# Strassen FFN trunk: first FFN weight operands split ahead of time and kept in DRAM, operand sums moved from GpSimd to VectorE, norm delays retuned

A Trainium2 kernel in Tile, reviewed for correctness before it was run.

## The reference

~~~python
import jax, jax.numpy as jnp
from jax import lax
import numpy as np
D_MODEL = 1024
BATCH = 1
SEQ = 1024
DEPTH = 2
N_MIXERS = 2
HG_HEADS = 8
HG_DK = D_MODEL // HG_HEADS
HG_DV = D_MODEL // HG_HEADS
HG_KDIM = HG_HEADS * HG_DK
HG_VDIM = HG_HEADS * HG_DV
HG_CHUNK = 64
N_HGRN = (DEPTH + 1) // 2
LRU_WIDTH = D_MODEL
LRU_BLOCKS = 4
LRU_BW = LRU_WIDTH // LRU_BLOCKS
CONV_WIDTH = 4
LRU_C = 8.0
N_LRU = DEPTH // 2
D_FF = ((8 * D_MODEL // 3 + 255) // 256) * 256
EPS = 1e-6
kernel_name = "hgrn2_rglru_interleaved_trunk"
def rmsnorm(x, w):
    xf = x.astype(jnp.float32)
    y = xf * lax.rsqrt(jnp.mean(xf * xf, axis=-1, keepdims=True) + EPS) * w.astype(jnp.float32)
    return y.astype(x.dtype)
def hgrn2_mixer(h, w_in, lb, norm_w, w_out):
    B, S, _ = h.shape
    C = HG_CHUNK
    nc = S // C
    proj = h @ w_in
    q, fl, v, g = jnp.split(proj, [HG_KDIM, 2 * HG_KDIM, 2 * HG_KDIM + HG_VDIM], axis=-1)
    q = jax.nn.silu(q.astype(jnp.float32))
    fl = fl.astype(jnp.float32)
    lbv = lb.astype(jnp.float32)
    log_f = jnp.logaddexp(jnp.log(lbv), jnp.log1p(-lbv) + jax.nn.log_sigmoid(fl))
    k = (1.0 - lbv) * jax.nn.sigmoid(-fl)
    def to_chunks(t, d):
        return t.reshape(B, nc, C, HG_HEADS, d).transpose(1, 0, 3, 2, 4)
    qc = to_chunks(q, HG_DK)
    kc = to_chunks(k, HG_DK)
    vc = to_chunks(v.astype(jnp.float32), HG_DV)
    bc = jnp.cumsum(to_chunks(log_f, HG_DK), axis=3)
    causal = jnp.tril(jnp.ones((C, C), dtype=bool))[:, :, None]
    def step(state, inp):
        qb, kb, vb, bb = inp
        rel = bb[:, :, :, None, :] - bb[:, :, None, :, :]
        decay = jnp.exp(jnp.where(causal, rel, -jnp.inf))
        scores = jnp.einsum('bhtk,bhtsk,bhsk->bhts', qb, decay, kb)
        o = jnp.einsum('bhts,bhsv->bhtv', scores, vb) + jnp.einsum('bhtk,bhkv->bhtv', qb * jnp.exp(bb), state)
        b_last = bb[:, :, -1, :]
        state = jnp.exp(b_last)[..., None] * state + jnp.einsum(
            'bhsk,bhsv->bhkv', kb * jnp.exp(b_last[:, :, None, :] - bb), vb)
        return state, o
    s0 = jnp.zeros((B, HG_HEADS, HG_DK, HG_DV), jnp.float32)
    _, oc = lax.scan(step, s0, (qc, kc, vc, bc))
    o = oc.transpose(1, 0, 3, 2, 4).reshape(B, S, HG_HEADS, HG_DV)
    o = o * lax.rsqrt(jnp.mean(o * o, axis=-1, keepdims=True) + EPS) * norm_w.astype(jnp.float32)
    o = o.reshape(B, S, HG_VDIM) * jax.nn.silu(g.astype(jnp.float32))
    return o.astype(h.dtype) @ w_out
def rglru_mixer(h, w_in, conv_w, conv_b, wa, ba, wx, bx, lam, w_out):
    B, S, _ = h.shape
    proj = h @ w_in
    y, u = jnp.split(proj, [LRU_WIDTH], axis=-1)
    y = jax.nn.gelu(y.astype(jnp.float32))
    u = u.astype(jnp.float32)
    u_pad = jnp.pad(u, ((0, 0), (CONV_WIDTH - 1, 0), (0, 0)))
    cw = conv_w.astype(jnp.float32)
    uc = conv_b.astype(jnp.float32)
    for tap in range(CONV_WIDTH):
        uc = uc + u_pad[:, tap:tap + S, :] * cw[tap]
    ub = uc.reshape(B, S, LRU_BLOCKS, LRU_BW)
    r = jax.nn.sigmoid(jnp.einsum('bsnc,ncd->bsnd', ub, wa.astype(jnp.float32)).reshape(B, S, LRU_WIDTH)
                       + ba.astype(jnp.float32))
    ig = jax.nn.sigmoid(jnp.einsum('bsnc,ncd->bsnd', ub, wx.astype(jnp.float32)).reshape(B, S, LRU_WIDTH)
                        + bx.astype(jnp.float32))
    log_a = -LRU_C * r * jax.nn.softplus(-lam.astype(jnp.float32))
    a = jnp.exp(log_a)
    b_in = jnp.sqrt(-jnp.expm1(2.0 * log_a)) * (ig * uc)
    def combine(left, right):
        a1, b1 = left
        a2, b2 = right
        return a1 * a2, a2 * b1 + b2
    _, hs = lax.associative_scan(combine, (a, b_in), axis=1)
    return (hs * y).astype(h.dtype) @ w_out
def swiglu(h, w_in, w_out):
    gate, up = jnp.split(h @ w_in, [D_FF], axis=-1)
    return (jax.nn.silu(gate) * up) @ w_out
def setup_inputs(seed: int = 0) -> dict:
    key = jax.random.key(seed)
    ks = jax.random.split(key, 24)
    f32 = jnp.float32
    D = D_MODEL
    def nrm(k, shape, fan_in):
        return jax.random.normal(k, shape, f32) * (fan_in ** -0.5)
    x = jax.random.normal(ks[0], (BATCH, SEQ, D), f32)
    norm_mix = 1.0 + 0.02 * jax.random.normal(ks[1], (DEPTH, D), f32)
    norm_ffn = 1.0 + 0.02 * jax.random.normal(ks[2], (DEPTH, D), f32)
    norm_final = 1.0 + 0.02 * jax.random.normal(ks[3], (D,), f32)
    hgrn_w_in = nrm(ks[4], (N_HGRN, D, 2 * HG_KDIM + 2 * HG_VDIM), D)
    hgrn_lb = 0.1 * jax.random.normal(ks[5], (N_HGRN + 1, HG_KDIM), f32)
    hgrn_norm = 1.0 + 0.02 * jax.random.normal(ks[6], (N_HGRN, HG_DV), f32)
    hgrn_w_out = nrm(ks[7], (N_HGRN, HG_VDIM, D), HG_VDIM)
    lru_w_in = nrm(ks[8], (N_LRU, D, 2 * LRU_WIDTH), D)
    lru_conv_w = nrm(ks[9], (N_LRU, CONV_WIDTH, LRU_WIDTH), CONV_WIDTH)
    lru_conv_b = 0.01 * jax.random.normal(ks[10], (N_LRU, LRU_WIDTH), f32)
    lru_wa = nrm(ks[11], (N_LRU, LRU_BLOCKS, LRU_BW, LRU_BW), LRU_BW)
    lru_ba = 0.01 * jax.random.normal(ks[12], (N_LRU, LRU_WIDTH), f32)
    lru_wx = nrm(ks[13], (N_LRU, LRU_BLOCKS, LRU_BW, LRU_BW), LRU_BW)
    lru_bx = 0.01 * jax.random.normal(ks[14], (N_LRU, LRU_WIDTH), f32)
    a0 = jax.random.uniform(ks[15], (N_LRU, LRU_WIDTH), f32, 0.9, 0.999)
    s = a0 ** (1.0 / LRU_C)
    lru_lambda = jnp.log(s) - jnp.log1p(-s)
    lru_w_out = nrm(ks[16], (N_LRU, LRU_WIDTH, D), LRU_WIDTH)
    ffn_w_in = nrm(ks[17], (DEPTH, D, 2 * D_FF), D)
    ffn_w_out = nrm(ks[18], (DEPTH, D_FF, D), D_FF)
    return {"x": x, "norm_mix": norm_mix, "norm_ffn": norm_ffn, "norm_final": norm_final,
            "hgrn_w_in": hgrn_w_in, "hgrn_lb": hgrn_lb, "hgrn_norm": hgrn_norm, "hgrn_w_out": hgrn_w_out,
            "lru_w_in": lru_w_in, "lru_conv_w": lru_conv_w, "lru_conv_b": lru_conv_b,
            "lru_wa": lru_wa, "lru_ba": lru_ba, "lru_wx": lru_wx, "lru_bx": lru_bx,
            "lru_lambda": lru_lambda, "lru_w_out": lru_w_out,
            "ffn_w_in": ffn_w_in, "ffn_w_out": ffn_w_out}
def reference(x, norm_mix, norm_ffn, norm_final, hgrn_w_in, hgrn_lb, hgrn_norm, hgrn_w_out,
              lru_w_in, lru_conv_w, lru_conv_b, lru_wa, lru_ba, lru_wx, lru_bx, lru_lambda, lru_w_out,
              ffn_w_in, ffn_w_out):
    lb_all = jnp.cumsum(jax.nn.softmax(hgrn_lb.astype(jnp.float32), axis=0), axis=0)
    for l in range(DEPTH):
        j = l // N_MIXERS
        hn = rmsnorm(x, norm_mix[l])
        if l % N_MIXERS == 0:
            mix = hgrn2_mixer(hn, hgrn_w_in[j], lb_all[j], hgrn_norm[j], hgrn_w_out[j])
        else:
            mix = rglru_mixer(hn, lru_w_in[j], lru_conv_w[j], lru_conv_b[j], lru_wa[j], lru_ba[j],
                              lru_wx[j], lru_bx[j], lru_lambda[j], lru_w_out[j])
        x = x + mix
        x = x + swiglu(rmsnorm(x, norm_ffn[l]), ffn_w_in[l], ffn_w_out[l])
    return rmsnorm(x, norm_final)
_drawn_inputs = setup_inputs
def setup_inputs(seed=0):
    import zlib
    import numpy as np
    out = dict(_drawn_inputs(seed))
    spreads = {}
    factors = {'norm_ffn': 2.933,
     'norm_final': 27.164,
     'hgrn_lb': 6.736,
     'hgrn_norm': 4.136,
     'lru_ba': 200.0,
     'lru_bx': 64.0,
     'lru_conv_b': 8.0,
     'lru_wa': 3.044}
    for name, (base, spread) in spreads.items():
        noise = np.random.default_rng([zlib.crc32(name.encode()), seed]).standard_normal(out[name].shape)
        drawn = base * np.exp(spread * noise) if base else spread * noise
        out[name] = __import__('jax').numpy.asarray(drawn.astype(out[name].dtype))
    for name, factor in factors.items():
        out[name] = (out[name] * factor).astype(out[name].dtype)
    return out
~~~

## The kernel before

This version passed the check below.

Parts that the change does not touch are left out, as marked.

~~~python
import math
from contextlib import ExitStack
import concourse.bass as bass
import concourse.tile as tile
from concourse import mybir
from concourse.masks import make_identity
from concourse._compat import with_exitstack
F32 = mybir.dt.float32
F32R = mybir.dt.float32r
I32 = mybir.dt.int32
U8 = mybir.dt.uint8
AF = mybir.ActivationFunctionType
ALU = mybir.AluOpType
P = 128
H = 512
EPS = 1e-6
GELU_C = 0.7978845608028654
N_ST, N_OUT = 7000.0, 1500.0
N_T = 1000.0
BLO = "010"
DELAY = {
    "n10": (12000.0, 8000.0),
    "n11": (34000.0, 4000.0),
    "n20": (7000.0, 3000.0),
    "n21": (7000.0, 3000.0),
    "n30": (12000.0, 8000.0),
    "n31": (34000.0, 4000.0),
}
TAILS = (1, 3)
GRP = 4
LASTO = ((0, 0), None, (1, 0), None, (0, 1), (1, 1))
G_PL = 5500.0
LATE = 1
LASTC = 2
N_F, N_G = 2000.0, 2000.0
XC = 8, 0
Q1, Q2, Q3, Q4 = 4000.0, 600.0, 9000.0, 4
W_AT = (4, 6)
AHEAD = 3
NBT = 1
BT = ("F", "slab")
WL = "01000"
G_LV, G_PK, G_PU, G_PO, LAG = 1300.0, 1000.0, 1500.0, 5500.0, 1000.0
@with_exitstack
def tile_trunk(
    ctx: ExitStack,
    tc: tile.TileContext,
    x: bass.AP,
    norm_mix: bass.AP,
    norm_ffn: bass.AP,
    norm_final: bass.AP,
    hgrn_w_in: bass.AP,
    hgrn_lb: bass.AP,
    hgrn_norm: bass.AP,
    hgrn_w_out: bass.AP,
    lru_w_in: bass.AP,
    lru_conv_w: bass.AP,
# ... lines 58 to 63 left out
    lru_w_out: bass.AP,
    ffn_w_in: bass.AP,
    ffn_w_out: bass.AP,
    out: bass.AP,
):
    nc = tc.nc
    _, S, D = x.shape
    KT = D // P
    NHALF = S // H
    CPH = H // P
    DFF = ffn_w_out.shape[1]
    NH = hgrn_w_in.shape[2] // (4 * P)
    NB = lru_wa.shape[1]
    cp = ctx.enter_context(tc.tile_pool(name="const", bufs=1))
    sp = ctx.enter_context(tc.tile_pool(name="work", bufs=2))
    ps = ctx.enter_context(tc.tile_pool(name="psum", bufs=8, space=bass.MemoryType.PSUM))
    dp = ctx.enter_context(tc.tile_pool(name="spill", bufs=1, space=bass.MemoryType.DRAM))
    keep = tc.keep_in_program_order
    fix = [True]
    def ordered(f):
        def g(*args, **kwargs):
            ins = f(*args, **kwargs)
            return keep(ins) if fix[0] else ins
        return g
    tt = ordered(nc.vector.tensor_tensor)
# ... lines 89 to 91 left out
    act = ordered(nc.scalar.activation)
    dma = ordered(nc.sync.dma_start)
    mm = nc.tensor.matmul
    BUFS = {"slab": 57, "x": 16, "raw": 6, "whi": 6, "wlo": 6, "F": 1}
    def t2k(tag, name, dtype=F32):
        return sp.tile([P, H], dtype, tag=tag, name=name, bufs=BUFS.get(tag, 2))
    def slab(name, dtype=F32):
        return t2k("slab", name, dtype)
    def psb(name):
        return ps.tile([P, H], F32, tag="p", name=name, bufs=8)
    def pe(ins):
        return keep(ins)
    ident = cp.tile([P, P], F32, name="ident")
    make_identity(nc, ident[:])
    ones = cp.tile([P, P], F32, name="ones")
    nc.vector.memset(ones[:], 1.0)
    identi = cp.tile([P, P], U8, name="identi")
    nc.vector.tensor_copy(identi[:], ident[:])
    masks = {}
    def make_mask(m):
# ... lines 112 to 126 left out
        mi = cp.tile([P, P], U8, name=f"mask{m}")
# ... lines 128 to 130 left out
    xd = {(d, half): dp.tile([P, H], F32, name=f"xd{d}_{half}") for half in range(NHALF) for d in range(KT)}
# ... lines 132 to 160 left out
    def factors_x(half):
        st = sp.tile([P, CPH], F32, tag="st0", name=f"st0_{half}")
        sq = sq0[half][:].rearrange("p (c f) -> p c f", f=P)
        keep(nc.vector.tensor_reduce(st[:], sq, mybir.AxisListType.X, ALU.add))
        rs = cp.tile([P, CPH], F32, name=f"rsx{half}")
        vcopy(rs[:], rsqrt(f"n0{half}", st[:], 1.0 / D, CPH))
        return rs[:]
    def split(name, src, tag="slab", lo_engine=None, kept=False):
        hi = t2k({"slab": "slab", "w": "whi"}[tag], f"hi_{name}", F32R)
        lo = t2k({"slab": "slab", "w": "wlo"}[tag], f"lo_{name}", F32R)
# ... lines 171 to 174 left out
        return hi, lo
    def halves(name, src, lo_engine=None):
        hi, lo = slab(f"hi_{name}", F32R), slab(f"lo_{name}", F32R)
        act(hi[:], src, AF.Copy)
        sub = (lo_engine or nc.vector).tensor_tensor
        return (hi, lo), lambda: keep(sub(lo[:], src, hi[:], ALU.subtract))
    def load(name, src, tag="raw"):
        raw = t2k(tag, f"raw_{name}")
        w = raw[:]
# ... lines 184 to 186 left out
        return raw[:]
    def w_cols(name, w, c0, tag="w", lo_engine=None):
        src = w[:, c0 : c0 + P].rearrange("(k p) f -> p k f", p=P)
        raws = [load(f"{name}_{j}", src[:, 4 * j : 4 * j + 4, :]) for j in range(KT // 4)]
# ... lines 191 to 194 left out
        return res
    def w_row(name, w, r, lo_engine=None, tag="w"):
        raws = [load(f"{name}_{j}", w[r : r + P, j * H : (j + 1) * H]) for j in range(D // H)]
        res = []
# ... lines 199 to 221 left out
    def finish(c):
        while c in jobs:
            step(c)
    def gemm(pt, ops, first=True, last=True, skip=False, ns=648):
        n = len(ops)
        for i, ((wh, wl), (xh, xl)) in enumerate(ops):
# ... lines 228 to 232 left out
    def rsqrt(name, src, scale, n):
        m = sp.tile([P, n], F32, tag="rs_m", name=f"rm_{name}")
        ts(m[:], src, scale, EPS, ALU.mult, ALU.add)
        yi = sp.tile([P, n], I32, tag="rs_i", name=f"ri_{name}")
        ts(yi[:], m[:].bitcast(I32), -0.5, 1597463007.0, ALU.mult, ALU.add)
        y = yi[:].bitcast(F32)
        for it in range(3):
            a = sp.tile([P, n], F32, tag="rs_a", name=f"ra_{name}_{it}")
            yn = sp.tile([P, n], F32, tag="rs_y", name=f"ry_{name}_{it}")
# ... lines 242 to 258 left out
    def row_scale(name, rs, n_bc):
        dg = sp.tile([P, CPH, P], F32, tag="slab", name=f"dg_{name}", bufs=BUFS["slab"])
# ... lines 261 to 272 left out
    def norm_half(name, wname, wi, half):
# ... lines 274 to 277 left out
        for d in range(KT):
            h = slab(f"hf_{nm}_{d}")
            stt(h[:], half_of(d, half), pc(wname, wi * KT + d), bc[:], ALU.mult, ALU.mult)
            hi, lo = split(f"hn_{nm}_{d}", h[:], lo_engine=nc.gpsimd if d % 2 else None)
            hn[half].append((hi[:], lo[:]))
            yield 0.0
    sops = {}
    rowf, rowjobs = {}, {}
    def row_factor(half):
# ... lines 287 to 294 left out
    def norm_strassen(name, wname, wi, half):
# ... lines 296 to 298 left out
            h = slab(f"hs_{nm}_{d}")
            act(h[:], half_of(d, half), AF.Copy, scale=pc(wname, wi * KT + d))
            return h
        def stats():
            rowjobs[half] = start(row_factors(nm, half))
            step(rowjobs[half])
            for d in range(KT):
                put_away(d, half)
        if half == 0:
            rowf.clear()
            sops["f"] = []
            for d in range(KT):
                h = scaled(d)
                sops["f"].append(h)
                key = "11" if d < K2 else "21"
                sops.setdefault(key, []).append(split(f"b_{nm}_{d}", h[:], lo_engine=nc.gpsimd))
            stats()
            return
            yield
        b11, b21 = sops["f"][:K2], sops["f"][K2:]
        b12, b22 = [], []
        pool = lambda *args: keep(nc.gpsimd.tensor_tensor(*args))
        def part(key, j, src, on_pool=False):
            r, low = halves(f"{key}_{nm}_{j}", src[:], nc.gpsimd if on_pool else None)
            def end():
                low()
                sops.setdefault(key, []).append(r)
            return end
        def step_t1(j):
            b12.append(scaled(j))
            pool(b11[j][:], b12[j][:], b11[j][:], ALU.subtract)
            return part("t1", j, b11[j])
        def step_22(j):
            b22.append(scaled(K2 + j))
            return part("22", j, b22[j])
        def step_t2(j):
            keep(tt(b11[j][:], b22[j][:], b11[j][:], ALU.subtract))
            pool(b12[j][:], b22[j][:], b12[j][:], ALU.subtract)
            return part("t2", j, b11[j])
        def step_t3(j):
            if j == 0:
                stats()
            return part("t3", j, b12[j])
        def step_t4(j):
            pool(b21[j][:], b11[j][:], b21[j][:], ALU.subtract)
            return part("t4", j, b21[j], True)
        low = None
        for f in (step_t1, step_22, step_t2, step_t3, step_t4):
            for j in range(K2):
                nxt = f(j)
                yield N_T
                if low:
                    low()
                low = nxt
        low()
    def hn_ops(ws, half):
        return list(zip(ws, hn[half]))
    def add_x(d, half, po):
        xs = half_of(d, half)
        tt(xs, xs, po[:], ALU.add)
    rates = []
    def lower_bounds():
        lbm, lb0, lb1, omlb = small("lbm"), small("lb0"), small("lb1"), small("omlb")
        tt(lbm[:], pcs("lb", 0, KT), pcs("lb", KT, KT), ALU.max)
        tt(lb0[:], pcs("lb", 0, KT), lbm[:], ALU.subtract)
        tt(lb1[:], pcs("lb", KT, KT), lbm[:], ALU.subtract)
        act(lb0[:], lb0[:], AF.Exp)
        act(lb1[:], lb1[:], AF.Exp)
# ... lines 367 to 370 left out
    def hgrn(norms, after):
        w_in, w_out = hgrn_w_in[0], hgrn_w_out[0]
        KD = NH * P
        operand, side, second, factors, raws = norms
        ws0, omlb = [], []
        ats = [sp.tile([P, CPH, P], F32, tag="slab", name=f"at{i}", bufs=BUFS["slab"]) for i in range(2)]
        n_at = [0]
        state = {}
        def core(h, half, hd, qt, ft, kt, vt, sink, flags):
            nm = f"{h}_{half}"
            ct = lambda a, c: a[:, c * P : (c + 1) * P]
            at = ats[n_at[0] % 2]
            n_at[0] += 1
# ... lines 384 to 394 left out
            while m < P:
                lv = psb(f"lv{m}_{nm}")
                if m < 64:
                    second = lambda a: a.rearrange("p (b h m) -> p b h m", h=2, m=m)[:, :, 1, :]
                    lvc = lambda c: lv[:, c * 64 : (c + 1) * 64]
                    for c in range(CPH):
                        pe(
# ... lines 402 to 469 left out
            ss = sp.tile([P, CPH], F32, tag="ss", name=f"ss_{nm}")
# ... lines 471 to 494 left out
        def drain_tail(n=0):
            for c in cores[: max(len(cores) - n, 0)]:
                while c in cores and not c[2]["tail"]:
                    step(c)
        def value_split(hp, j, raw, lo_engine=None):
            hi, lo = split(f"v{hp}_{j}", raw, "w", lo_engine, bool(lo_engine))
            return [(hi[:, k * 2 * P : (k + 1) * 2 * P], lo[:, k * 2 * P : (k + 1) * 2 * P]) for k in range(2)]
# ... lines 502 to 534 left out
        def values(hp, half, wv):
# ... lines 536 to 545 left out
            return vt
        def unit(h, half, hd, ws, vt, sink):
            wf, wq, wg = ws
            nm = f"{h}_{half}"
# ... lines 550 to 584 left out
        def out_w(hp, j, tag="w"):
            res = []
            for h in (2 * hp, 2 * hp + 1):
                hi, lo = split(f"ho{h}_{j}", load(f"ho{h}_{j}", w_out[h * P : (h + 1) * P, j * H : (j + 1) * H]), tag, nc.gpsimd)
                res.append((hi, lo))
            return res
        def out_half(hps, j, wss, hf):
            G = H // P
            pos = [psb(f"ho_{hps[0]}_{j * G + i}_{hf}") for i in range(G)] if len(hps) > 1 else [None] * G
            for n, (hp, ws) in enumerate(zip(hps, wss)):
                sk = sinks[2 * hp : 2 * hp + 2]
                first, end = n == 0, n == len(hps) - 1
                for i in range(G):
                    while cores and any(hf not in t for t in sk):
                        step(cores[0])
                    pos[i] = pos[i] or psb(f"ho_{hp}_{j * G + i}_{hf}")
                    q = slice(i * P, (i + 1) * P)
                    ops = [((w[0][:, q], w[1][:, q]), (t[hf][0][:], t[hf][1][:])) for w, t in zip(ws, sk)]
                    gemm(pos[i][:], ops, first, end, len(hps) > 1)
                    if end:
                        add_x(j * G + i, hf, pos[i])
        def out_pair(hp, j, ws, halves=range(NHALF)):
            for hf in halves:
                out_half([hp], j, [ws], hf)
        sinks = []
        for h in range(NH):
# ... lines 611 to 615 left out
            if hd == 0:
                wv = value_weights(hp) if h else []
                if h == 0:
# ... lines 619 to 621 left out
                    for a in ats:
                        keep(nc.gpsimd.memset(a[:], 0.0))
                    factors.job = start(second())
                else:
                    vts = [values(hp, half, wv) for half in range(NHALF)]
            ws = ws0 if h == 0 else []
            for n, c0 in (("f", KD), ("q", 0), ("g", 3 * KD))[len(ws) :]:
                ws.append(w_cols(f"{n}{h}", w_in, c0 + h * P, "w" if h else "slab", nc.gpsimd if h else None))
            fix[0] = False
            gates = [unit(h, 0, hd, ws, vts[0], sink)]
            if h == 0:
                while len(hn[1]) < KT:
                    step(factors.job)
                vts.append(values(hp, 1, wv))
            gates.append(unit(h, 1, hd, ws, vts[1], sink))
            for g in gates:
                if g:
                    g()
            if hd == 0 and 0 < h < NH - 2:
                for j in range(D // H):
                    out_pair(hp - 1, j, out_w(hp - 1, j))
        last = [
            (hp, j, out_w(hp, j, tag)) for hp, tag in ((NH // 2 - 2, "w"), (NH // 2 - 1, "slab")) for j in range(D // H)
        ]
        for args in last:
            out_pair(*args, [0])
        n0 = start(after(0))
        for args in last:
            out_pair(*args, [1])
        drain()
        return [n0, start(after(1))]
    def decay_rates():
        sw, sden, ssq, sser = small("sw"), small("sden"), small("ssq"), small("sser")
        nhz, ncz = small("nhz"), small("ncz")
        lam = pcs("lam", 0, KT)
        keep(act(sw[:], lam, AF.Abs))
        act(sw[:], sw[:], AF.Exp, scale=-1.0)
        keep(ts(sden[:], sw[:], 2.0, None, ALU.add))
        nc.vector.reciprocal(sden[:], sden[:])
        tt(sw[:], sw[:], sden[:], ALU.mult)
# ... lines 662 to 672 left out
    def lru(norms, after):
        w_in, w_out = lru_w_in[0], lru_w_out[0]
        TB = lru_wa.shape[2] // P
        W = NB * TB * P
        tails, carry = {}, {}
        nhz, ncz = rates
        def conv_half(n, half, ws):
            res = []
            for i in range(TB):
                c = n * TB + i
                nm = f"{c}_{half}"
                pu = psb(f"pu_{nm}")
                gemm(pu[:], hn_ops(ws[i], half))
                uc = slab(f"uc_{nm}")
                act(uc[:], pu[:], AF.Identity, bias=pc("cb", c), scale=pc("cw", 3 * KT + c))
# ... lines 688 to 692 left out
                if half + 1 < NHALF:
                    tails[c] = sp.tile([P, 3], F32, tag="tail", name=f"tail_{nm}")
                    nc.vector.tensor_copy(tails[c][:], pu[:, H - 3 : H])
                res.append((uc, split(f"uc{nm}", uc[:])))
            return res
        def conv_w(n):
            return [w_cols(f"u{n * TB + i}", w_in, W + (n * TB + i) * P, "w", nc.gpsimd) for i in range(TB)]
        def gelu_w(c, tag="w"):
            return w_cols(f"y{c}", w_in, c * P, tag, nc.gpsimd)
        def gelu2(c, half, wy):
            nm = f"{c}_{half}"
# ... lines 704 to 711 left out
        def recur(n, ucs, y2s, res, hold):
# ... lines 713 to 716 left out
            for half in range(NHALF):
# ... lines 718 to 744 left out
                for i in range(TB):
# ... lines 746 to 756 left out
                    if half + 1 < NHALF:
                        carry[c] = sp.tile([P, 1], F32, tag="carry", name=f"carry_{nm}")
# ... lines 759 to 763 left out
        def mixed(n, i, half, y2s, res, hold):
            y2 = y2s[i, half]
            stt(y2[:], hold[i, half][:], 0.5, y2[:], ALU.mult, ALU.mult)
            res[i, half] = split(f"my{n * TB + i}_{half}", y2[:])
        def project(n, my, ws, halves=range(NHALF)):
            for d in range(KT):
                for hf in halves:
# ... lines 771 to 778 left out
        for n in range(NB):
# ... lines 780 to 793 left out
            else:
                ucs.append(conv_half(n, 1, wu))
                wys[0] = gelu_w(c0)
                if n < NB - 1:
                    for half in range(NHALF):
                        y2s[0, half] = gelu2(c0, half, wys[0])
                    ws = project_w(n - 1)
                    project(n - 1, prev, ws, [0])
                    project(n - 1, prev, ws, [1])
            my, hold = {}, {}
            if n == NB - 1:
                wl = project_w(n, "slab")
                rec = recur(n, ucs, y2s, my, hold)
                for what in LASTO:
# ... lines 808 to 810 left out
                    i, half = what
                    wys[i] = wys.get(i) or gelu_w(c0 + i)
                    y2s[what] = gelu2(c0 + i, half, wys[i])
                    if what in hold:
# ... lines 815 to 817 left out
            for half in recur(n, ucs, y2s, my, hold):
                for i in range(1, TB):
                    if (i, half) in y2s:
                        continue
                    wys[i] = wys.get(i) or gelu_w(c0 + i)
                    y2s[i, half] = gelu2(c0 + i, half, wys[i])
                    mixed(n, i, half, y2s, my, hold)
            if n < NB - 1:
                prev = my
        ws = project_w(NB - 2)
        project(NB - 2, prev, ws, [0])
        project(NB - 1, my, wl, [0])
        n0 = start(after(0))
        for d0 in range(0, KT, GRP):
            pos = [psb(f"po_l_{d0 + i}_1") for i in range(GRP)]
            for part, m, w in ((0, prev, ws), (1, my, wl)):
                for i in range(GRP):
                    ops = [(wt[d0 + i], (m[k, 1][0][:], m[k, 1][1][:])) for k, wt in enumerate(w)]
                    gemm(pos[i][:], ops, part == 0, part == 1, True)
            for i in range(GRP):
                add_x(d0 + i, 1, pos[i])
        return [n0, start(after(1))]
    def ffn(l, norms, after):
        w_in, w_out = ffn_w_in[l], ffn_w_out[l]
        NF = DFF // P
        K2 = KT // 2
        add = nc.gpsimd.tensor_tensor
        spilled = lambda n: [dp.tile([P, H], F32, name=f"{n}d{l}_{j}") for j in range(NF // 2)]
        hd = {k: spilled(f"h{k}") for k in ("b11", "b21", "b22", "t1", "t2", "t3", "t4")}
        wd = {k: spilled(f"w{k}") for k in ("s1", "s2", "s3", "s4")}
        def products(pts, name, srcs, op, first=True, w_lo=None):
            ws = [split(f"{name}_{i}", src, "w", w_lo) for i, src in enumerate(srcs)]
            for k in range(K2):
                q = slice(k * P, (k + 1) * P)
                while len(sops.get(op, ())) <= k:
                    step(norms[1])
                for pt, (hi, lo) in zip(pts, ws):
                    xh, xl = sops[op][k]
                    gemm(pt[:], [((hi[:, q], lo[:, q]), (xh[:], xl[:]))], first and k == 0, True, True)
        def product(pt, name, src, op, first=True):
            products([pt], name, [src], op, first)
        def quarter(f, up, j, tag="raw"):
            src = w_in[j * D // 2 : (j + 1) * D // 2, up * DFF + f * P : up * DFF + (f + 1) * P]
            return load(f"fi{l}_{f}_{up}_{j}", src.rearrange("(k p) f -> p k f", p=P), tag)
        def begin(f, c11=None, saved=False, tag="raw"):
            nm = f"{l}_{f}"
            c11 = c11 or t2k("x", f"c11_{nm}")
            a11, a12 = quarter(f, 0, 0, tag), quarter(f, 0, 1, tag)
            pa, pb = psb(f"pa_{nm}"), psb(f"pb_{nm}")
            w_lo = nc.gpsimd if f < 3 and BLO[f] == "1" else None
            products([pa], f"a11_{nm}", [a11], "11", True, w_lo)
            products([pb], f"a12_{nm}", [a12], "21", True, w_lo)
            p1 = t2k("x", f"p1_{nm}") if saved else None
            first = p1 or c11
            act(first[:], pa[:], AF.Copy)
            tt(c11[:], first[:], pb[:], ALU.add)
            return a11, a12, p1 or pa, c11
        def gate(t, half):
            tt(t[:], t[:], row_factor(half), ALU.mult)
            act(t[:], t[:], AF.Silu)
        def sums(f, a11, a12, tag="raw"):
            a21, a22 = quarter(f, 1, 0), quarter(f, 1, 1, tag)
            s1, s2 = t2k("D", f"s1_{l}_{f}")[:], t2k("E", f"s2_{l}_{f}")[:]
            add(s1, a21, a22, ALU.add)
            add(s2, s1, a11, ALU.subtract)
            add(a12, a12, s2, ALU.subtract)
            add(a11, a11, a21, ALU.subtract)
            return s1, s2, a11, a12, a22
        hidden, later = {}, []
        def spill(where, t):
            nc.sync.dma_start(where[:], t)
        def store(f, half, t):
            key = f"b{f % 2 + 1}{2 - half}"
            hidden[f, half] = t
            if key != "b12":
                spill(hd[key][f // 2], t[:])
            if (f ^ 1, half ^ 1) in hidden and len([k for k in hidden if k[0] // 2 == f // 2]) == 4:
                later.append((x_sums, f // 2))
        def x_sums(j):
            b12, b11, b22, b21 = [hidden.pop((f, half))[:] for f in (2 * j, 2 * j + 1) for half in range(2)]
            add(b11, b12, b11, ALU.subtract)
            spill(hd["t1"][j], b11)
            add(b12, b22, b12, ALU.subtract)
            spill(hd["t3"][j], b12)
            add(b22, b22, b11, ALU.subtract)
            spill(hd["t2"][j], b22)
            add(b21, b21, b22, ALU.subtract)
            spill(hd["t4"][j], b21)
        def w_sums(j):
            a = {}
            for r in range(2):
                for c in range(2):
                    a[r, c] = t2k("x", f"da{l}_{j}_{r}{c}")
                    src = w_out[(2 * j + c) * P : (2 * j + c + 1) * P, r * H : (r + 1) * H]
                    nc.sync.dma_start(a[r, c][:], src)
            a11, a12, a21, a22 = [a[k][:] for k in ((0, 0), (0, 1), (1, 0), (1, 1))]
            add(a22, a21, a22, ALU.add)
            spill(wd["s1"][j], a22)
            add(a21, a11, a21, ALU.subtract)
            spill(wd["s3"][j], a21)
            add(a11, a22, a11, ALU.subtract)
            spill(wd["s2"][j], a11)
            add(a12, a12, a11, ALU.subtract)
            spill(wd["s4"][j], a12)
        def sums_due():
            while later:
                f, j = later.pop(0)
                f(j)
        def rest(f, a11, a12, pa, c11, then=None, saved=False):
            nm = f"{l}_{f}"
            p1, pa = (pa, psb(f"pe_{nm}")) if saved else (None, pa)
            def evict(o):
                if p1:
                    tt(o[:], p1[:], pa[:], ALU.add)
                else:
                    act(o[:], pa[:], AF.Copy)
            s1, s2, s3, s4, a22 = sums(f, a11, a12)
            if then:
                then()
            pc_, pd = psb(f"pc_{nm}"), psb(f"pd_{nm}")
            product(pa, f"s2_{nm}", s2, "t2", saved)
            sums_due()
            if not saved:
                gate(c11, 0)
            u2 = t2k("x", f"u2_{nm}")
            evict(u2)
            product(pc_, f"s1_{nm}", s1, "t1")
            product(pa, f"s3_{nm}", s3, "t3", False)
            u3 = t2k("u", f"u3_{nm}")
            evict(u3)
            c22 = t2k("u", f"c22_{nm}")
            tt(c22[:], u3[:], pc_[:], ALU.add)
            product(pd, f"a22_{nm}", a22, "t4")
            tt(u3[:], u3[:], pd[:], ALU.subtract)
            tt(c11[:], c11[:], u3[:], ALU.mult)
            store(f, 0, c11)
            product(pc_, f"s4_{nm}", s4, "22", False)
            tt(u2[:], u2[:], pc_[:], ALU.add)
            gate(u2, 1)
            tt(u2[:], u2[:], c22[:], ALU.mult)
            store(f, 1, u2)
        def rest_pair(begun, ss):
            F2 = range(len(begun))
            banks = lambda n: [psb(f"{n}_{l}_{f}") for f in F2]
            col = lambda i: [t[i] for t in ss]
            pas = [b[2] for b in begun]
            p5, p3 = banks("p5"), banks("p3")
            products(p5, f"s1_{l}", col(0), "t1", True, WLO[0])
            products(p3, f"s4_{l}", col(3), "22", True, WLO[1])
            products(pas, f"s2_{l}", col(1), "t2", False, WLO[2])
            u2, u5, c12 = [], [], []
            for f in F2:
                for ts_, n in ((u2, "u2"), (u5, "u5"), (c12, "c12")):
                    ts_.append(t2k("x", f"{n}_{l}_{f}"))
                act(u2[f][:], pas[f][:], AF.Copy)
                tt(u5[f][:], u2[f][:], p5[f][:], ALU.add)
                tt(c12[f][:], u5[f][:], p3[f][:], ALU.add)
            p7 = banks("p7")
            products(p7, f"s3_{l}", col(2), "t3", True, WLO[3])
            for f in F2:
                tt(u2[f][:], u2[f][:], p7[f][:], ALU.add)
                tt(u5[f][:], u5[f][:], p7[f][:], ALU.add)
            p4 = banks("p4")
            products(p4, f"a22_{l}", col(4), "t4", True, WLO[4])
            for f in F2:
                tt(u2[f][:], u2[f][:], p4[f][:], ALU.subtract)
                c11 = begun[f][3]
                tt(c11[:], c11[:], u2[f][:], ALU.mult)
                store(f, 0, c11)
            def second_halves(_):
                for f in F2:
                    gate(c12[f], 1)
                    tt(c12[f][:], c12[f][:], u5[f][:], ALU.mult)
                    store(f, 1, c12[f])
            later.append((second_halves, None))
        NJ, DG, TAIL = NF // 2, KT // 2, TAILS[l]
        sub, plus = ALU.subtract, ALU.add
        def fetch(name, src, tag="slab"):
            t = t2k(tag, f"ld_{name}")
            keep(nc.sync.dma_start(t[:], src))
            return t[:]
        def w_part(name, f, cols, tag="raw"):
            return fetch(name, w_out[f * P : (f + 1) * P, cols * H : (cols + 1) * H], tag)
        def pair(name, wsrc, xsrc, w_lo, tag):
            w = split(f"w{name}", wsrc, tag, w_lo)
            return w, split(f"x{name}", xsrc)
        def mul(pt, ops, first=False, tiles=range(DG), c=slice(0, H)):
            (wh, wl), (xh, xl) = ops
            for i in tiles:
                q = slice(i * P, (i + 1) * P)
                gemm(pt[i][:, c], [((wh[:, q], wl[:, q]), (xh[:, c], xl[:, c]))], first, True, True, c_ns(c))
        def c_ns(c):
            return 648.0 * (c.stop - c.start) / H
        def loads(r, j):
            nm = f"{l}_{r}_{j}"
            top, bot = 2 * j, 2 * j + 1
            if r == 0:
                tags = ("x", "x") if j < 2 else ("raw", "raw") if j < 3 else ("raw", "slab")
                a11, b11 = w_part(f"a11{nm}", top, 0, tags[0]), fetch(f"b11{nm}", hd["b11"][j][:], tags[1])
                return a11, b11, w_part(f"a12{nm}", bot, 0, tags[0]), fetch(f"b21{nm}", hd["b21"][j][:], tags[1])
            if r == 3:
                return w_part(f"a22{nm}", bot, 1), fetch(f"t4{nm}", hd["t4"][j][:])
            keys = (("s2", "t2"), ("s1", "t1")) if r == 1 else (("s3", "t3"), ("s4", "b22"))
            return [fetch(f"{k}{nm}", d[k][j][:], t) for ks in keys for k, d, t in zip(ks, (wd, hd), ("raw", "slab"))]
        def items(n, r, j, ld):
            nm = f"{l}_{r}_{j}"
            tag = "w" if r == 0 and j < 2 else "slab"
            first = pair(f"1{nm}", ld[0], ld[1], None if n < 4 else nc.gpsimd, tag)
            return first, pair(f"2{nm}", ld[2], ld[3], None, tag) if len(ld) > 2 else None
        def close(name, d, half, pt, c=slice(0, H)):
            y = t2k("D" if d % 2 else "E", f"y{name}{l}_{d}_{half}_{c.start}")
# ... lines 1029 to 1031 left out
        def close_a(r):
            for i in range(DG):
                d, half = [(i, 1), (i, 0), (DG + i, 0), (DG + i, 1)][r]
                close("a", d, half, pa[i])
        def close_b(r):
            for i in range(DG):
                d, half = [(i, 1), (DG + i, 0), (i, 0)][r]
                close("b", d, half, pb[i])
        seq = [(r, j) for r in range(4) for j in range(NJ)]
        lds, its = {}, {}
        backs = {(0, 6): [(0, 1)], (1, 6): [(0, 0), (DG, 0)], (3, 4): [(DG, 1)]}
        def ahead(n, n_ld):
            if n in lds and n not in its:
                its[n] = items(n, *seq[n], lds[n])
            for m in range(n + 1, min(n + n_ld + 1, len(seq))):
                if m not in lds:
                    for d, half in backs.get(seq[m], ()):
                        bring_back(range(d, d + DG), half)
                    lds[m] = loads(*seq[m])
        WLO = [nc.gpsimd if c == "1" else None for c in WL]
        finish(norms[0])
        ex = [t2k(BT[i], f"c11_{l}_{2 + i}") for i in range(NBT)]
        begun, ss = [], []
        for f in range(2):
            begun.append(begin(f))
            ss.append(sums(f, *begun[f][:2], "x" if f else "raw"))
        begun += [begin(2 + i, ex[i], True, "x") for i in range(NBT)]
        for b in begun:
            gate(b[3], 0)
        rest_pair(begun[:2], ss)
        finish(norms[1])
        for f in range(2, 2 + NBT):
            rest(f, quarter(f, 0, 0), quarter(f, 0, 1), *begun[f][2:], saved=True)
        made = []
        for f in range(2 + NBT, NF - 1):
            if f % 2 or f in (4, 8):
                later.append((w_sums, len(made)))
                made.append(f)
            rest(f, *begin(f))
        b0 = begin(NF - 1)
        for n in range(2):
            lds[n] = loads(*seq[n])
        rest(NF - 1, *b0, lambda: lds.update({2: loads(*seq[2])}))
        for n in range(2):
            its[n] = items(n, *seq[n], lds[n])
        sops.clear()
        pa, pb = [[psb(f"p{n}_{l}_{i}") for i in range(DG)] for n in "ab"]
        res = []
        late = None
        for n, (r, j) in enumerate(seq):
            ahead(n + 2, 3)
            if n == 5:
                sums_due()
            for m in (3, 4, 5) if r == 3 else ():
                ahead(n + m, 1)
            ia, ib = its[n]
            if n < len(seq) - TAIL:
                mul(pa, ia, n == 0)
            elif n == len(seq) - 1:
                NC = CPH // LASTC if l else CPH
                if l:
                    final_squares(1, range(DG), 0, CPH)
                for c0 in range(0, CPH, NC):
                    c = slice(c0 * P, (c0 + NC) * P)
                    for i in range(DG):
                        for m in range(TAIL):
                            mul(pa, its[n - TAIL + 1 + m][0], tiles=[i], c=c)
                        if l:
                            close("a", DG + i, 1, pa[i], c)
                    if l:
                        res.append(start(after(1, c0, NC, DG)))
            if late:
                rb, jb, ops = late
                mul(pb, ops, rb < 2 and jb == 0)
                if jb == NJ - 1:
                    close_b(rb)
                    if rb == 2:
                        res.append(start(after(0)))
            late = ib and (r, j, ib)
            if j == NJ - 1 and (l == 0 or r < 3):
                close_a(r)
        return res if l else res + [start(after(1))]
    accs = {}
    def final_squares(half, ds, c0, n):
# ... lines 1116 to 1130 left out
        for d in ds:
            xs = half_of(d, half)[:, q]
            act(xs, xs, AF.Copy, scale=pc("fin", d))
    def final(half, c0=0, n=CPH, first=0):
        nm = f"fin{half}_{c0}"
        final_squares(half, range(first, KT), c0, n)
        yield N_ST if half == 0 else N_F
        st = psb(f"st_{nm}")
        for i in range(n):
            t = slice((c0 + i) * P, (c0 + i + 1) * P)
            pe(mm(st[:, i : i + 1], accs[half][:, t], ones[:, 0:1], start=True, stop=False))
            sq = accs[half, c0][:, i * P : (i + 1) * P]
            pe(mm(st[:, i : i + 1], sq, ones[:, 0:1], start=False, stop=True))
        rs = rsqrt(nm, st[:, :n], 1.0 / D, n)
        if half:
# ... lines 1146 to 1180 left out
    mix = cp.tile([P, 2 * KT], F32, name="mix")
    nrows = sum(v.shape[0] for _, v in vecs)
    prm = cp.tile([P, nrows], F32, name="prm")
    col = {"mix": 0}
    def load_rows():
        r0 = 0
        for name, v in vecs:
            dma(rows[r0 : r0 + v.shape[0], :], v)
            col[name] = r0
            r0 += v.shape[0]
    def turn_rows(o, src, n):
        pt = psb("prm_ps")
        pe(nc.tensor.transpose(pt[:, :n], src[:n, :], ident[:n, :n]))
# ... lines 1194 to 1199 left out
    def small(name, n=KT):
        return cp.tile([P, n], F32, name=name)
# ... lines 1202 to 1264 left out
_INS = [
# ... lines 1266 to 1269 left out
_OUTS = [((1, 1024, 1024), "float32")]
def kernel(**inputs):
# ... lines 1272 to 1278 left out
    for name in _INS:
        a = _np.ascontiguousarray(inputs[name])
        arrays[f"in_{name}_dram"] = a
        args.append(nc.dram_tensor(f"in_{name}_dram", a.shape, _mybir.dt.from_np(a.dtype), kind="ExternalInput").ap())
    for i, (shape, dtype) in enumerate(_OUTS):
        dt = _mybir.dt.from_np(_np.dtype(dtype))
        args.append(nc.dram_tensor(f"out_{i}_dram", shape, dt, kind="ExternalOutput").ap())
# ... lines 1286 to 1290 left out
~~~

## The change

The start of each FFN is held up by loading, combining and splitting weights for its first columns. The new `weights_ahead` does that work earlier: during HGRN heads 3 to 5 for layer 0, and during the second round of layer 0's output product for layer 1. The float32r hi/lo halves go to DRAM, and `made_ready` brings them straight into the `whi`/`wlo` slots, so `begin` and `rest_pair` need only DMA and matmuls. With the critical stretch relieved, the activation-side Strassen sums move to VectorE and the norm delays are retuned.

~~~diff
--- before.py
+++ after.py
@@ -16,16 +16,15 @@
 EPS = 1e-6
 GELU_C = 0.7978845608028654
 N_ST, N_OUT = 7000.0, 1500.0
 N_T = 1000.0
-BLO = "010"
 DELAY = {
     "n10": (12000.0, 8000.0),
-    "n11": (34000.0, 4000.0),
+    "n11": (25500.0, 6000.0),
     "n20": (7000.0, 3000.0),
     "n21": (7000.0, 3000.0),
     "n30": (12000.0, 8000.0),
-    "n31": (34000.0, 4000.0),
+    "n31": (25500.0, 6000.0),
 }
 TAILS = (1, 3)
 GRP = 4
 LASTO = ((0, 0), None, (1, 0), None, (0, 1), (1, 1))
@@ -38,9 +37,8 @@
 W_AT = (4, 6)
 AHEAD = 3
 NBT = 1
 BT = ("F", "slab")
-WL = "01000"
 G_LV, G_PK, G_PU, G_PO, LAG = 1300.0, 1000.0, 1500.0, 5500.0, 1000.0
 @with_exitstack
 def tile_trunk(
     ctx: ExitStack,
@@ -310,39 +308,38 @@
             for d in range(KT):
                 h = scaled(d)
                 sops["f"].append(h)
                 key = "11" if d < K2 else "21"
-                sops.setdefault(key, []).append(split(f"b_{nm}_{d}", h[:], lo_engine=nc.gpsimd))
+                sops.setdefault(key, []).append(split(f"b_{nm}_{d}", h[:]))
             stats()
             return
             yield
         b11, b21 = sops["f"][:K2], sops["f"][K2:]
         b12, b22 = [], []
-        pool = lambda *args: keep(nc.gpsimd.tensor_tensor(*args))
-        def part(key, j, src, on_pool=False):
-            r, low = halves(f"{key}_{nm}_{j}", src[:], nc.gpsimd if on_pool else None)
+        def part(key, j, src):
+            r, low = halves(f"{key}_{nm}_{j}", src[:])
             def end():
                 low()
                 sops.setdefault(key, []).append(r)
             return end
         def step_t1(j):
             b12.append(scaled(j))
-            pool(b11[j][:], b12[j][:], b11[j][:], ALU.subtract)
+            keep(tt(b11[j][:], b12[j][:], b11[j][:], ALU.subtract))
             return part("t1", j, b11[j])
         def step_22(j):
             b22.append(scaled(K2 + j))
             return part("22", j, b22[j])
         def step_t2(j):
             keep(tt(b11[j][:], b22[j][:], b11[j][:], ALU.subtract))
-            pool(b12[j][:], b22[j][:], b12[j][:], ALU.subtract)
             return part("t2", j, b11[j])
         def step_t3(j):
             if j == 0:
                 stats()
+            keep(tt(b12[j][:], b22[j][:], b12[j][:], ALU.subtract))
             return part("t3", j, b12[j])
         def step_t4(j):
-            pool(b21[j][:], b11[j][:], b21[j][:], ALU.subtract)
-            return part("t4", j, b21[j], True)
+            keep(tt(b21[j][:], b11[j][:], b21[j][:], ALU.subtract))
+            return part("t4", j, b21[j])
         low = None
         for f in (step_t1, step_22, step_t2, step_t3, step_t4):
             for j in range(K2):
                 nxt = f(j)
@@ -636,8 +633,10 @@
             gates.append(unit(h, 1, hd, ws, vts[1], sink))
             for g in gates:
                 if g:
                     g()
+            if 3 <= h < 6:
+                weights_ahead(0, h - 3, "raw", nc.gpsimd)
             if hd == 0 and 0 < h < NH - 2:
                 for j in range(D // H):
                     out_pair(hp - 1, j, out_w(hp - 1, j))
         last = [
@@ -836,18 +835,43 @@
                     gemm(pos[i][:], ops, part == 0, part == 1, True)
             for i in range(GRP):
                 add_x(d0 + i, 1, pos[i])
         return [n0, start(after(1))]
+    ready = {}
+    def weights_ahead(l, f, tag, lo_engine):
+        w_in = ffn_w_in[l]
+        add = nc.gpsimd.tensor_tensor
+        def quarter(up, j):
+            src = w_in[j * D // 2 : (j + 1) * D // 2, up * DFF + f * P : up * DFF + (f + 1) * P]
+            return load(f"wa{l}_{f}_{up}_{j}", src.rearrange("(k p) f -> p k f", p=P), tag)
+        def put(op, src):
+            parts = split(f"wa{op}_{l}_{f}", src, "w", lo_engine)
+            ready[l, f, op] = [dp.tile([P, H], F32, name=f"{n}{op}_{l}_{f}") for n in ("wh", "wl")]
+            for where, t in zip(ready[l, f, op], parts):
+                nc.sync.dma_start(where[:], t[:].bitcast(F32))
+        a11, a12 = quarter(0, 0), quarter(0, 1)
+        put("a11", a11)
+        put("a12", a12)
+        if f > 1:
+            return
+        a21, a22 = quarter(1, 0), quarter(1, 1)
+        s3 = t2k(tag, f"was3_{l}_{f}")[:]
+        add(s3, a11, a21, ALU.subtract)
+        add(a21, a21, a22, ALU.add)
+        add(a11, a21, a11, ALU.subtract)
+        add(a12, a12, a11, ALU.subtract)
+        for op, src in (("s1", a21), ("s4", a12), ("s2", a11), ("s3", s3), ("a22", a22)):
+            put(op, src)
     def ffn(l, norms, after):
         w_in, w_out = ffn_w_in[l], ffn_w_out[l]
         NF = DFF // P
         K2 = KT // 2
         add = nc.gpsimd.tensor_tensor
         spilled = lambda n: [dp.tile([P, H], F32, name=f"{n}d{l}_{j}") for j in range(NF // 2)]
         hd = {k: spilled(f"h{k}") for k in ("b11", "b21", "b22", "t1", "t2", "t3", "t4")}
         wd = {k: spilled(f"w{k}") for k in ("s1", "s2", "s3", "s4")}
-        def products(pts, name, srcs, op, first=True, w_lo=None):
-            ws = [split(f"{name}_{i}", src, "w", w_lo) for i, src in enumerate(srcs)]
+        def products(pts, name, srcs, op, first=True):
+            ws = [src if type(src) is tuple else split(f"{name}_{i}", src, "w") for i, src in enumerate(srcs)]
             for k in range(K2):
                 q = slice(k * P, (k + 1) * P)
                 while len(sops.get(op, ())) <= k:
                     step(norms[1])
@@ -855,29 +879,33 @@
                     xh, xl = sops[op][k]
                     gemm(pt[:], [((hi[:, q], lo[:, q]), (xh[:], xl[:]))], first and k == 0, True, True)
         def product(pt, name, src, op, first=True):
             products([pt], name, [src], op, first)
-        def quarter(f, up, j, tag="raw"):
+        def quarter(f, up, j):
             src = w_in[j * D // 2 : (j + 1) * D // 2, up * DFF + f * P : up * DFF + (f + 1) * P]
-            return load(f"fi{l}_{f}_{up}_{j}", src.rearrange("(k p) f -> p k f", p=P), tag)
-        def begin(f, c11=None, saved=False, tag="raw"):
+            return load(f"fi{l}_{f}_{up}_{j}", src.rearrange("(k p) f -> p k f", p=P))
+        def made_ready(f, op):
+            parts = [t2k(tag, f"{tag}{op}_{l}_{f}", F32R) for tag in ("whi", "wlo")]
+            for t, where in zip(parts, ready[l, f, op]):
+                nc.sync.dma_start(t[:].bitcast(F32), where[:])
+            return tuple(parts)
+        def begin(f, ws=None, c11=None, saved=False):
             nm = f"{l}_{f}"
             c11 = c11 or t2k("x", f"c11_{nm}")
-            a11, a12 = quarter(f, 0, 0, tag), quarter(f, 0, 1, tag)
+            a11, a12 = ws or (quarter(f, 0, 0), quarter(f, 0, 1))
             pa, pb = psb(f"pa_{nm}"), psb(f"pb_{nm}")
-            w_lo = nc.gpsimd if f < 3 and BLO[f] == "1" else None
-            products([pa], f"a11_{nm}", [a11], "11", True, w_lo)
-            products([pb], f"a12_{nm}", [a12], "21", True, w_lo)
+            product(pa, f"a11_{nm}", a11, "11")
+            product(pb, f"a12_{nm}", a12, "21")
             p1 = t2k("x", f"p1_{nm}") if saved else None
             first = p1 or c11
             act(first[:], pa[:], AF.Copy)
             tt(c11[:], first[:], pb[:], ALU.add)
             return a11, a12, p1 or pa, c11
         def gate(t, half):
             tt(t[:], t[:], row_factor(half), ALU.mult)
             act(t[:], t[:], AF.Silu)
-        def sums(f, a11, a12, tag="raw"):
-            a21, a22 = quarter(f, 1, 0), quarter(f, 1, 1, tag)
+        def sums(f, a11, a12):
+            a21, a22 = quarter(f, 1, 0), quarter(f, 1, 1)
             s1, s2 = t2k("D", f"s1_{l}_{f}")[:], t2k("E", f"s2_{l}_{f}")[:]
             add(s1, a21, a22, ALU.add)
             add(s2, s1, a11, ALU.subtract)
             add(a12, a12, s2, ALU.subtract)
@@ -955,31 +983,31 @@
             tt(u2[:], u2[:], pc_[:], ALU.add)
             gate(u2, 1)
             tt(u2[:], u2[:], c22[:], ALU.mult)
             store(f, 1, u2)
-        def rest_pair(begun, ss):
+        def rest_pair(begun, ws):
             F2 = range(len(begun))
             banks = lambda n: [psb(f"{n}_{l}_{f}") for f in F2]
-            col = lambda i: [t[i] for t in ss]
+            col = lambda op: [ws[f, op] for f in F2]
             pas = [b[2] for b in begun]
             p5, p3 = banks("p5"), banks("p3")
-            products(p5, f"s1_{l}", col(0), "t1", True, WLO[0])
-            products(p3, f"s4_{l}", col(3), "22", True, WLO[1])
-            products(pas, f"s2_{l}", col(1), "t2", False, WLO[2])
+            products(p5, "s1", col("s1"), "t1", True)
+            products(p3, "s4", col("s4"), "22", True)
+            products(pas, "s2", col("s2"), "t2", False)
             u2, u5, c12 = [], [], []
             for f in F2:
                 for ts_, n in ((u2, "u2"), (u5, "u5"), (c12, "c12")):
                     ts_.append(t2k("x", f"{n}_{l}_{f}"))
                 act(u2[f][:], pas[f][:], AF.Copy)
                 tt(u5[f][:], u2[f][:], p5[f][:], ALU.add)
                 tt(c12[f][:], u5[f][:], p3[f][:], ALU.add)
             p7 = banks("p7")
-            products(p7, f"s3_{l}", col(2), "t3", True, WLO[3])
+            products(p7, "s3", col("s3"), "t3", True)
             for f in F2:
                 tt(u2[f][:], u2[f][:], p7[f][:], ALU.add)
                 tt(u5[f][:], u5[f][:], p7[f][:], ALU.add)
             p4 = banks("p4")
-            products(p4, f"a22_{l}", col(4), "t4", True, WLO[4])
+            products(p4, "a22", col("a22"), "t4", True)
             for f in F2:
                 tt(u2[f][:], u2[f][:], p4[f][:], ALU.subtract)
                 c11 = begun[f][3]
                 tt(c11[:], c11[:], u2[f][:], ALU.mult)
@@ -1047,19 +1075,18 @@
                 if m not in lds:
                     for d, half in backs.get(seq[m], ()):
                         bring_back(range(d, d + DG), half)
                     lds[m] = loads(*seq[m])
-        WLO = [nc.gpsimd if c == "1" else None for c in WL]
         finish(norms[0])
         ex = [t2k(BT[i], f"c11_{l}_{2 + i}") for i in range(NBT)]
-        begun, ss = [], []
-        for f in range(2):
-            begun.append(begin(f))
-            ss.append(sums(f, *begun[f][:2], "x" if f else "raw"))
-        begun += [begin(2 + i, ex[i], True, "x") for i in range(NBT)]
+        ws = {(f, op): made_ready(f, op) for f in range(2 + NBT) for op in ("a11", "a12")}
+        ws.update({(f, op): made_ready(f, op) for op in ("s1", "s4", "s2", "s3", "a22") for f in range(2)})
+        of = lambda f: (ws[f, "a11"], ws[f, "a12"])
+        begun = [begin(f, of(f)) for f in range(2)]
+        begun += [begin(2 + i, of(2 + i), ex[i], True) for i in range(NBT)]
         for b in begun:
             gate(b[3], 0)
-        rest_pair(begun[:2], ss)
+        rest_pair(begun[:2], ws)
         finish(norms[1])
         for f in range(2, 2 + NBT):
             rest(f, quarter(f, 0, 0), quarter(f, 0, 1), *begun[f][2:], saved=True)
         made = []
@@ -1081,8 +1108,10 @@
         for n, (r, j) in enumerate(seq):
             ahead(n + 2, 3)
             if n == 5:
                 sums_due()
+            if l == 0 and r == 1 and j % 3 == 1 and j < 9:
+                weights_ahead(1, j // 3, "x", None)
             for m in (3, 4, 5) if r == 3 else ():
                 ahead(n + m, 1)
             ia, ib = its[n]
             if n < len(seq) - TAIL:
~~~

## The check

The check is the build for the chip, then a run in the instruction-level simulator with its race detector on. The run must end, and the outputs must be finite and agree with the reference within bounds. The ways it can end:

A. it passes
B. a data race: two accesses to the same memory (SBUF, PSUM or DRAM) that nothing orders, a PSUM bank conflict among them
C. a semaphore race: a wait that different increments can meet, or an increment or clear that is not ordered with a wait and can change what the wait sees
D. deadlock or hang: instructions wait on each other for ever, whether the build finds the cycle, the simulator stops, or the run times out
E. NaN or inf turns up in an output or on the way
F. wrong values: finite, but they differ from the reference by more than the check allows
G. a read of memory that was never written or still holds another tile's data, or an access out of bounds
H. the build refuses the kernel: no space, an operand or instruction that the hardware rules do not allow, or a check of the builder such as low-precision accumulation
I. the chip stops the program with an error

## The review, before the run

**Algebra.** `weights_ahead` forms s3 = a11−a21, then a21 becomes s1 = a21+a22, a11 becomes s2 = s1−a11, and a12 becomes s4 = a12−s2. These match `sums`, and `put` pairs each name with the right tile. a11 and a12 are split before they are overwritten. Safe.

**DRAM spill and dtypes.** Each `ready` tile has its own name, is written once and read once, and is tracked like `hd`/`wd`. Both DMAs view the float32r tile as F32. That avoids a casting DMA, which the Trainium skill's DMA page allows only from GpSimd. A small risk remains that the builder wants float32r matmul operands written as float32r.

**`whi`/`wlo` (6 slots each).** `made_ready` is called 16 times before any product. The load order is a11/a12 for f = 0, 1, 2, then s1, s4, s2, s3, a22 for f = 0, 1. The products consume in the same order. The loads are not kept, so the seventh waits only for the first product's matmuls. No cycle.

**HGRN call, tag `raw` (6 slots).** It needs a11, a12, a21, a22 and s3, so five at once. Earlier raw tiles are released by their splits. It fits.

**Strassen sums on VectorE.** `b12 = b22 − b12` now sits in `step_t3`, after t1 has used b12. `stats()` still runs before t2's last operand is appended, so half 1 is put away before `rest_pair` writes its six `x` tiles. Safe.

**PSUM.** Bank use in `begin` and `rest_pair` is unchanged.

**Layer-1 call, tag `x` (16 slots).** This deserves the least trust. The 16 slots match the residual: 8 values of d times 2 halves. `put_away` empties them and `bring_back` refills them; its body is not shown, but the LRU's slab budget leaves no other place for the residual.

NF = 22, so NJ = 11, and `(1, 6)` is n = 17. `ahead(n + 2, 3)` issues loads up to m = n+5:

- At n = 1, m reaches `(0, 6)`, and 4 residual tiles return (d 0–3, half 1).
- At n = 12, m reaches 17, and `(1, 6): [(0, 0), (DG, 0)]` returns 8 more.

The first layer-1 call has `r == 1 and j % 3 == 1`, so j = 1 and n = 12. It stands after `ahead` in the same trip. Twelve slots are therefore claimed first in code order. None is released during this FFN, because the tiles are updated in place and read by the next norm and by the LRU's `add_x`. Four slots remain.

The call with f = 0 loads a11, a12, a21 and a22 into those four. Then `s3 = t2k(tag, ...)` must be first written by `add(s3, a11, a21, ALU.subtract)`, which is a seventeenth tile.

None of the four can be released before that write:

- a11 and a21 are its inputs and are overwritten afterwards.
- a22 is read by `add(a21, a21, a22, ALU.add)`, which must wait until s3's add has read a21.
- a12 waits for the new a11.

s3 thus waits for a slot whose release waits for s3. The later splits' ordered ACT copies are stuck behind it.

The placement fits a reading in which `(1, 6)` takes its tiles at j = 6: two five-tile calls at j = 1 and 4, and a two-tile call at j = 7. The lookahead of five brings them at j = 1 instead. Before this change nothing else used `x` after round 0, so the 12 tiles fitted.

Other `x` users are gone by then: the round-0 loads are split, and the last hidden tiles are freed by `sums_due()` at n = 5. They do not change the count.

**Numerics.** The same hi/lo split is stored and reloaded bit for bit. Safe.

Chances: A 23%, B 3%, C 1%, D 63%, E 1%, F 2%, G 2%, H 5%, I 0%.

Forecast: D.

## The result

The version deadlocked.

~~~text
DeadlockException: Deadlock detected!
Tile was3_1_0_10745 (needed by I-10746, InstTensorTensor from kernel.py::858) is waiting for a slot of tag 'x' of pool 'work' (bufs=16); all of that tag's slots are held by raw_wa1_0_0_0_10721, raw_wa1_0_0_1_10723, raw_wa1_0_1_0_10741, raw_wa1_0_1_1_10743, xT0_0_10697, xT0_1_10129, xT1_0_10699, xT1_1_10131, xT2_0_10701, xT2_1_10133, xT3_0_10703, xT3_1_10135, xT4_0_10705, xT5_0_10707, xT6_0_10709, xT7_0_10711.
If the tiles on a line above must be live at the same time, raise bufs= for their tag or give some of them another tag.
  line 1315, in kernel: with _tile.TileContext(nc) as tc:
~~~

## The repair

A later version passed the same check. Against the failing version:

~~~diff
--- before.py
+++ after.py
@@ -1103,20 +1103,20 @@
             its[n] = items(n, *seq[n], lds[n])
         sops.clear()
         pa, pb = [[psb(f"p{n}_{l}_{i}") for i in range(DG)] for n in "ab"]
         res = []
         late = None
         for n, (r, j) in enumerate(seq):
             ahead(n + 2, 3)
             if n == 5:
                 sums_due()
-            if l == 0 and r == 1 and j % 3 == 1 and j < 9:
-                weights_ahead(1, j // 3, "x", None)
+            if l == 0 and n in (6, 8, 10):
+                weights_ahead(1, (n - 6) // 2, "x", None)
             for m in (3, 4, 5) if r == 3 else ():
                 ahead(n + m, 1)
             ia, ib = its[n]
             if n < len(seq) - TAIL:
                 mul(pa, ia, n == 0)
             elif n == len(seq) - 1:
                 NC = CPH // LASTC if l else CPH
                 if l:
                     final_squares(1, range(DG), 0, CPH)
~~~

## Why

The fault is where the layer-1 call stands in the output loop of layer 0's `ffn`:

`if l == 0 and r == 1 and j % 3 == 1 and j < 9:`
`weights_ahead(1, j // 3, "x", None)`

NF is 22, so NJ is 11, and the calls fall at j = 1, 4 and 7 of round 1, which are n = 12, 15 and 18. Tag `x` has 16 slots.

**Residual tiles in code order.** `ahead(n + 2, 3)` loads items up to n+5.
- At n = 1 it reaches (0, 6), whose `backs` entry returns d 0–3 of half 1. That is 4 slots: xT0_1 to xT3_1.
- At n = 12 it first reaches m = 17, which is (1, 6). The entry `[(0, 0), (DG, 0)]` returns all of half 0. That is 8 slots: xT0_0 to xT7_0.

`ahead` stands before the call in the same trip, so 12 slots are taken when `weights_ahead` begins.

**The call.** Its four `quarter` loads take the last four slots: raw_wa1_0_0_0, raw_wa1_0_0_1, raw_wa1_0_1_0 and raw_wa1_0_1_1. Then `add(s3, a11, a21, ALU.subtract)` is the first write of `was3`, a seventeenth tile. Counting from the hunk header, that line is 858, the line the message names. The message lists exactly these 12 + 4 holders. Their numbers also run in this order: 10129–10135, 10697–10711, 10721–10743, then waiter I-10746.

**Why no slot comes free.** All holders stand before the waiter in code order, but each still has uses after it.
- a21 is overwritten by `add(a21, a21, a22, ALU.add)`, which must follow s3's read of a21.
- a22 is read by that same add.
- a11 is an input of s3 and is overwritten later from the new a21.
- a12 waits for the new a11.
- The eight half-0 tiles are still to go through `close_a` and `close_b` in rounds 1 and 2. The four half-1 tiles went through them at n = 10 and n = 11. All twelve are read again by the next layer.

The write of `was3` therefore waits for a slot, and the four weight tiles wait for that write.

**The repair.** The single changed condition is `if l == 0 and n in (6, 8, 10):` with index `(n - 6) // 2`. At those trips `ahead` has reached at most n = 11, 13 and 15, so (1, 6) is not yet fetched and only 4 residual tiles are live. `sums_due()` at n = 5 has already issued the last hidden-tile sums. The three calls need 5 + 5 + 2 = 12 tiles, because f = 2 returns early. Even with all of them live, 4 + 12 = 16 fits. Their last uses also precede n = 12 in code order, so the eight returning tiles can follow. This removes the overlap and does not merely silence the check.

The rest of the change stands unaltered in the version that passed: the `raw` calls during the HGRN heads, `made_ready`, the sums moved to VectorE, the `DELAY` values and the removal of `BLO` and `WL`. None of it caused the deadlock.

**Not settled.** Parts of `split` and `close` and all of `bring_back` are left out, so the exact edges that pin each residual slot cannot be read; the tool's list shows only that they were held. By the same count the call at n = 15 would also have needed a seventeenth slot had the first been moved alone. Not run.

## On a chip

The exception is raised on leaving `with _tile.TileContext(nc) as tc:`, while the kernel is being built, so no program came out that could hang a chip. It is more than an objection of the checker, because by the code 17 tiles must be live in 16 slots; this rests on the code and the tool message.

## The review in hindsight

The review was right in letter and in cause. The deciding step was to convert the call's condition into a loop trip and set it against the lookahead: "so j = 1 and n = 12. It stands after `ahead` in the same trip. Twelve slots are therefore claimed first in code order." It then went through the four loaded tiles one by one and found that none can be released before the write of s3. The tool named the same waiter and the same sixteen holders.

It was also right to clear the `raw` call during the HGRN heads, where five tiles fit in six slots; the later version kept that call and passed.

Two supporting statements go beyond what could be read. "None is released during this FFN" and "The later splits' ordered ACT copies are stuck behind it" rest partly on bodies that are left out. The tool's list confirms that the residual slots were held, but nothing shown confirms the second. The four weight tiles do not need it, since the adds alone hold them; that no residual slot comes free first rests on the tool's list.

## What to carry to other kernels

When a new step borrows the slots of a tag that is idle for part of a loop, count the tag's live tiles at the exact trip of the call, with prefetches taken at the trip that issues them and not the trip that uses them. Count the borrower's peak as well: in-place sums can keep all their inputs alive until the extra temporary has been written. Here a lookahead of five trips left four free slots for five tiles, and moving the calls ahead of that prefetch was enough.
